# Start-up of the first block: interleaving the layer-0 scale and shift streams with the first pw1 weight tiles, per-column finishing of the modulation, and packed accumulators for pw1

A Trainium2 kernel in Tile, reviewed for correctness before it was run.

## The reference

~~~python
import jax, jax.numpy as jnp
from jax import lax
import numpy as np
D_MODEL = 2048
BATCH = 1
SEQ = 256
DEPTH = 2
N_MIXERS = 2
N_CONV_LAYERS = (DEPTH + 1) // 2
N_GLA_LAYERS = DEPTH // 2
CONV_WIDTH = 31
GLA_HEADS = 4
GLA_DK = D_MODEL // 2
GLA_DV = D_MODEL
GLA_HEAD_K = GLA_DK // GLA_HEADS
GLA_HEAD_V = GLA_DV // GLA_HEADS
GLA_GATE_RANK = 16
GLA_GATE_TAU = 16.0
GLA_CHUNK = 64
GLA_IN_WIDTH = 2 * GLA_DK + 2 * GLA_DV + GLA_GATE_RANK
D_FF = -(-8 * D_MODEL // (3 * 256)) * 256
N_MOD = 6
EPS = 1e-6
kernel_name = "hybrid_conformerconv_gla_sandwich_adaln"
def rms_norm(x, gain):
    xf = x.astype(jnp.float32)
    y = xf * lax.rsqrt(jnp.mean(xf * xf, axis=-1, keepdims=True) + EPS)
    return (y * gain.astype(jnp.float32)).astype(x.dtype)
def layer_norm(x, gain, bias):
    xf = x.astype(jnp.float32)
    mu = jnp.mean(xf, axis=-1, keepdims=True)
    xc = xf - mu
    y = xc * lax.rsqrt(jnp.mean(xc * xc, axis=-1, keepdims=True) + EPS)
    return (y * gain.astype(jnp.float32) + bias.astype(jnp.float32)).astype(x.dtype)
def conformer_conv(h, w_pw1, b_pw1, w_dw, b_dw, ln_g, ln_b, w_pw2, b_pw2):
    u = h @ w_pw1 + b_pw1
    a, g = jnp.split(u, 2, axis=-1)
    u = a * jax.nn.sigmoid(g)
    u = lax.conv_general_dilated(
        u, w_dw[:, None, :], window_strides=(1,),
        padding=((CONV_WIDTH - 1, 0),),
        dimension_numbers=("NWC", "WIO", "NWC"),
        feature_group_count=D_MODEL) + b_dw
    u = jax.nn.silu(layer_norm(u, ln_g, ln_b))
    return u @ w_pw2 + b_pw2
def gla_mixer(h, w_in, w_gate_up, b_gate, norm_g, w_out):
    bsz, L, _ = h.shape
    proj = h @ w_in
    q, k, v, r, a = jnp.split(
        proj, [GLA_DK, 2 * GLA_DK, 2 * GLA_DK + GLA_DV, 2 * GLA_DK + 2 * GLA_DV], axis=-1)
    g = jax.nn.log_sigmoid((a @ w_gate_up + b_gate).astype(jnp.float32)) / GLA_GATE_TAU
    nc = L // GLA_CHUNK
    def to_chunks(t, dh):
        t = t.astype(jnp.float32).reshape(bsz, nc, GLA_CHUNK, GLA_HEADS, dh)
        return t.transpose(1, 0, 3, 2, 4)
    qc = to_chunks(q * (GLA_HEAD_K ** -0.5), GLA_HEAD_K)
    kc = to_chunks(k, GLA_HEAD_K)
    vc = to_chunks(v, GLA_HEAD_V)
    gc = to_chunks(g, GLA_HEAD_K)
    causal = jnp.tril(jnp.ones((GLA_CHUNK, GLA_CHUNK), dtype=bool))[:, :, None]
    def step(S, inp):
        qb, kb, vb, gb = inp
        b = jnp.cumsum(gb, axis=2)
        o_inter = jnp.einsum("bhcd,bhde->bhce", qb * jnp.exp(b), S)
        diff = jnp.where(causal, b[:, :, :, None, :] - b[:, :, None, :, :], -jnp.inf)
        scores = jnp.einsum("bhid,bhjd,bhijd->bhij", qb, kb, jnp.exp(diff))
        o_intra = jnp.einsum("bhij,bhje->bhie", scores, vb)
        b_last = b[:, :, -1:, :]
        S_new = S * jnp.exp(b_last[:, :, 0, :])[..., None] + jnp.einsum(
            "bhcd,bhce->bhde", kb * jnp.exp(b_last - b), vb)
        return S_new, o_inter + o_intra
    S0 = jnp.zeros((bsz, GLA_HEADS, GLA_HEAD_K, GLA_HEAD_V), jnp.float32)
    _, o = lax.scan(step, S0, (qc, kc, vc, gc))
    o = o.transpose(1, 0, 3, 2, 4).reshape(bsz, L, GLA_HEADS, GLA_HEAD_V)
    o = rms_norm(o, norm_g.reshape(GLA_HEADS, GLA_HEAD_V))
    o = o.reshape(bsz, L, GLA_DV).astype(h.dtype) * jax.nn.silu(r)
    return o @ w_out
def swiglu_ffn(h, w_in, w_out):
    gate, up = jnp.split(h @ w_in, 2, axis=-1)
    return (jax.nn.silu(gate) * up) @ w_out
def setup_inputs(seed: int = 0) -> dict:
    key = jax.random.key(seed)
    ks = iter(jax.random.split(key, 32))
    D = D_MODEL
    def nrm(shape, scale):
        return jax.random.normal(next(ks), shape, jnp.float32) * scale
    def gain(shape):
        return 1.0 + nrm(shape, 0.02)
    return {
        "x": nrm((BATCH, SEQ, D), 1.0),
        "c": nrm((BATCH, D), 1.0),
        "w_ada": nrm((DEPTH, D, N_MOD * D), D ** -0.5),
        "b_ada": nrm((DEPTH, N_MOD * D), 0.02),
        "pre_mix_g": gain((DEPTH, D)),
        "post_mix_g": gain((DEPTH, D)),
        "pre_ffn_g": gain((DEPTH, D)),
        "post_ffn_g": gain((DEPTH, D)),
        "conv_w_pw1": nrm((N_CONV_LAYERS, D, 2 * D), D ** -0.5),
        "conv_b_pw1": nrm((N_CONV_LAYERS, 2 * D), 0.02),
        "conv_w_dw": nrm((N_CONV_LAYERS, CONV_WIDTH, D), CONV_WIDTH ** -0.5),
        "conv_b_dw": nrm((N_CONV_LAYERS, D), 0.02),
        "conv_ln_g": gain((N_CONV_LAYERS, D)),
        "conv_ln_b": nrm((N_CONV_LAYERS, D), 0.02),
        "conv_w_pw2": nrm((N_CONV_LAYERS, D, D), D ** -0.5),
        "conv_b_pw2": nrm((N_CONV_LAYERS, D), 0.02),
        "gla_w_in": nrm((N_GLA_LAYERS, D, GLA_IN_WIDTH), D ** -0.5),
        "gla_w_gate_up": nrm((N_GLA_LAYERS, GLA_GATE_RANK, GLA_DK), GLA_GATE_RANK ** -0.5),
        "gla_b_gate": nrm((N_GLA_LAYERS, GLA_DK), 0.02),
        "gla_norm_g": gain((N_GLA_LAYERS, GLA_DV)),
        "gla_w_out": nrm((N_GLA_LAYERS, GLA_DV, D), GLA_DV ** -0.5),
        "ffn_w_in": nrm((DEPTH, D, 2 * D_FF), D ** -0.5),
        "ffn_w_out": nrm((DEPTH, D_FF, D), D_FF ** -0.5),
    }
def reference(x, c, w_ada, b_ada, pre_mix_g, post_mix_g, pre_ffn_g, post_ffn_g,
              conv_w_pw1, conv_b_pw1, conv_w_dw, conv_b_dw, conv_ln_g, conv_ln_b,
              conv_w_pw2, conv_b_pw2,
              gla_w_in, gla_w_gate_up, gla_b_gate, gla_norm_g, gla_w_out,
              ffn_w_in, ffn_w_out):
    c_act = jax.nn.silu(c)
    for i in range(DEPTH):
        mod = c_act @ w_ada[i] + b_ada[i]
        sh1, sc1, gt1, sh2, sc2, gt2 = jnp.split(mod[:, None, :], N_MOD, axis=-1)
        h = rms_norm(x, pre_mix_g[i]) * (1.0 + sc1) + sh1
        j = i // N_MIXERS
        if i % N_MIXERS == 0:
            y = conformer_conv(h, conv_w_pw1[j], conv_b_pw1[j], conv_w_dw[j], conv_b_dw[j],
                               conv_ln_g[j], conv_ln_b[j], conv_w_pw2[j], conv_b_pw2[j])
        else:
            y = gla_mixer(h, gla_w_in[j], gla_w_gate_up[j], gla_b_gate[j],
                          gla_norm_g[j], gla_w_out[j])
        x = x + gt1 * rms_norm(y, post_mix_g[i])
        h = rms_norm(x, pre_ffn_g[i]) * (1.0 + sc2) + sh2
        y = swiglu_ffn(h, ffn_w_in[i], ffn_w_out[i])
        x = x + gt2 * rms_norm(y, post_ffn_g[i])
    return x
_drawn_inputs = setup_inputs
def setup_inputs(seed=0):
    import zlib
    import numpy as np
    out = dict(_drawn_inputs(seed))
    spreads = {}
    factors = {'post_mix_g': 3.116,
     'post_ffn_g': 3.977,
     'conv_b_pw1': 4.207,
     'conv_ln_g': 3.003,
     'gla_b_gate': 8.0,
     'gla_norm_g': 179.471,
     'conv_ln_b': 4.084,
     'conv_b_pw2': 2.7}
    for name, (base, spread) in spreads.items():
        noise = np.random.default_rng([zlib.crc32(name.encode()), seed]).standard_normal(out[name].shape)
        drawn = base * np.exp(spread * noise) if base else spread * noise
        out[name] = __import__('jax').numpy.asarray(drawn.astype(out[name].dtype))
    for name, factor in factors.items():
        out[name] = (out[name] * factor).astype(out[name].dtype)
    return out
~~~

## The kernel before

This version passed the check below.

Parts that the change does not touch are left out, as marked.

~~~python
from contextlib import ExitStack
import concourse.bass as bass
import concourse.tile as tile
from concourse import mybir
from concourse._compat import with_exitstack
F32 = mybir.dt.float32
F32R = mybir.dt.float32r
I8 = mybir.dt.int8
AF = mybir.ActivationFunctionType
ALU = mybir.AluOpType
PSUM = bass.MemoryType.PSUM
P = 128
D = 2048
KD = D // P
T = 256
FF = 5632
KF = FF // P
KH = KF // 2
WIDTH = 31
PAD = WIDTH - 1
HEADS = 4
DK = 1024
KK = DK // P
RANK = 16
EPS = 1e-6
HEAD = 8
TILE = 16
HALF = 8
POOL_TILES = 4
LEAD = 8
EARLY = 4
CRITICAL = 3000
PE_TAPS = {KD - 2: 4, KD - 1: 12}
TBUFS = 5
FINAL_POOL = 10
SH1, SC1, GT1, SH2, SC2, GT2 = range(6)
PE_CHUNKS = (GT1, SC2, SH2)
PW1_GROUP = 4
def block_order(obs, kt, group):
    head, rest = obs[:group], obs[group:]
    return [(ob, k) for k in range(kt) for ob in head] + [(ob, k) for ob in rest for k in range(kt)]
PW1_OBS = [ob for i in range(KD) for ob in (i, KD + i)]
AQK_OBS = [2 * KK] + [ob for h in range(HEADS) for ob in (2 * h, 2 * h + 1, KK + 2 * h, KK + 2 * h + 1)]
def ffn_in_obs(half):
    return [ob for i in range(half * KH, (half + 1) * KH) for ob in (i, KF + i)]
ORDERS = {
    "pw1": block_order(PW1_OBS, KD, PW1_GROUP),
    "pw2": block_order(list(range(KD)), KD, HEAD),
    "aqk": block_order(AQK_OBS, KD, HEAD),
    "v": [(4 * g + j, k) for g in range(4) for k in range(KD) for j in range(4)],
    "r": block_order(list(range(KD)), KD, 0),
    "wo": block_order(list(range(KD)), KD, 0),
}
for _l in range(2):
    ORDERS[f"in{_l}0"] = block_order(ffn_in_obs(0), KD, HEAD)
    ORDERS[f"in{_l}1"] = block_order(ffn_in_obs(1), KD, 0)
    for _h in range(2):
        ORDERS[f"out{_l}{_h}"] = block_order(list(range(KD)), KH, 0)
def spread(main, extra, lead=0):
    out, done = list(main[:lead]), 0
    main = main[lead:]
# ... lines 62 to 64 left out
        out.extend(extra[done:want])
        done = want
    return out
def tile_order():
    def w(name):
        return [("w", name, i) for i in range(len(ORDERS[name]) // TILE)]
    def ada(layer, *chunks):
        return [("ada", layer, c * KD + i) for c in chunks for i in range(KD)]
    def adap(*chunks):
        return [("adap", PE_CHUNKS.index(c), k) for c in chunks for k in range(KD)]
    pw1, pw2 = w("pw1"), w("pw2")
    late = adap(*PE_CHUNKS)
    order = ada(0, SC1)
    order[2:2] = [("par", 0, 0)]
    order[4:4] = [("x", 0, 0)]
    shift = ada(0, SH1)
    order += shift[:4] + pw1[:1] + shift[4:7] + pw1[1:2] + shift[7:10] + pw1[2:3] + shift[10:13] + pw1[3:4] + shift[13:]
    order += spread(pw1[PW1_GROUP:], late[:26]) + late[26:36]
    order += spread(pw2[:10], late[36:]) + pw2[10:]
    ffn0 = w("in00") + w("out00") + w("in01") + w("out01")
    scale2 = ada(1, SC2)
    order += spread(ffn0, ada(0, GT2) + ada(1, SC1, SH1, GT1) + scale2[:EARLY] + [("masks", 0, 0)], LEAD)
    order += w("aqk")
    order += spread(w("v") + w("r") + w("wo")[:10], scale2[EARLY:] + ada(1, SH2)) + w("wo")[10:]
    order += spread(w("in10") + w("out10") + w("in11"), ada(1, GT2), LEAD) + w("out11")
    return order
COLS = {}
_at = 0
for _name, _n in [
    ("pre_mix_g", 2 * KD), ("post_mix_g", 2 * KD), ("pre_ffn_g", 2 * KD), ("post_ffn_g", 2 * KD),
    ("conv_b_pw1", 2 * KD), ("conv_b_dw", KD), ("conv_ln_g", KD), ("conv_ln_b", KD), ("conv_b_pw2", KD),
    ("gla_norm_g", KD), ("gla_b_gate", KK), ("b_ada", 2 * 6 * KD),
]:
    COLS[_name] = (_at, _n)
    _at += _n
NCOLS = _at
@with_exitstack
def trunk(ctx: ExitStack, tc: tile.TileContext, a: dict, out: bass.AP):
    nc = tc.nc
    const = ctx.enter_context(tc.tile_pool(name="const", bufs=1))
    rawp = ctx.enter_context(tc.tile_pool(name="rawp", bufs=6))
    hip = ctx.enter_context(tc.tile_pool(name="hip", bufs=3))
    lop = ctx.enter_context(tc.tile_pool(name="lop", bufs=3))
    tmp = ctx.enter_context(tc.tile_pool(name="tmp", bufs=2))
    ps = ctx.enter_context(tc.tile_pool(name="ps", bufs=4, space=PSUM))
    ps2 = ctx.enter_context(tc.tile_pool(name="ps2", bufs=1, space=PSUM))
    ones = const.tile([P, P], F32, tag="ones", name="ones")
    nc.vector.memset(ones, 1.0)
    crow = rawp.tile([P, D], F32, tag="raw", name="crow")
    nc.sync.dma_start(out=crow[:1, :], in_=a["c"])
    pre = ExitStack()
    early = pre.enter_context(tc.tile_pool(name="early", bufs=1))
    ccol = early.tile([P, KD], F32, tag="ccol", name="ccol")
    nc.sync.dma_start(out=ccol, in_=a["ccol"])
    cc = early.tile([P, KD, 32], F32, tag="cc", name="cc")
    ident = const.tile([P, P], F32, tag="ident", name="ident")
    x = const.tile([P, KD, T], F32, tag="x", name="x")
    par = const.tile([P, NCOLS], F32, tag="par", name="par")
    masks = const.tile([P, 8, P], I8, tag="masks", name="masks")
    cb = const.tile([P, D], F32, tag="cb", name="cb")
    for j in range(4):
        s = slice(j * 512, (j + 1) * 512)
        pc = ps.tile([P, 512], F32, tag="mm", name=f"cb{j}")
# ... lines 128 to 131 left out
    quad = early.tile([P, 4], F32, tag="quad", name="quad")
# ... lines 133 to 135 left out
    def col(name, i):
        return par[:, COLS[name][0] + i : COLS[name][0] + i + 1]
    def cols(name, i, n):
        return par[:, COLS[name][0] + i : COLS[name][0] + i + n]
    inv_d = const.tile([P, 1], F32, tag="inv_d", name="inv_d")
    nc.vector.memset(inv_d, 1.0 / D)
    two_d = const.tile([P, 1], F32, tag="two_d", name="two_d")
    nc.vector.memset(two_d, 2.0 / D)
    inv_e = const.tile([P, 1], F32, tag="inv_e", name="inv_e")
    nc.vector.memset(inv_e, HEADS / D)
    mhalf = const.tile([P, 2], F32, tag="mhalf", name="mhalf")
    nc.vector.memset(mhalf, -0.5)
    mod = const.tile([P, 2 * 6 * KD], F32, tag="mod", name="mod")
    der = const.tile([P, 8, KD], F32, tag="der", name="der")
    h = const.tile([P, KD, 2, T], F32R, tag="h", name="h")
    h_hi, h_lo = h[:, :, 0, :], h[:, :, 1, :]
    y = const.tile([P, KD, T], F32, tag="y", name="y")
    s_y = const.tile([P, T], F32, tag="s_y", name="s_y")
    s_z = const.tile([P, T], F32, tag="s_z", name="s_z")
    s_xz = const.tile([P, T], F32, tag="s_xz", name="s_xz")
    s_xx = const.tile([P, T], F32, tag="s_xx", name="s_xx")
    order = tile_order()
    ahead = 3
    state = {"next": 0, "emitted": 0, "used": 0}
    halves = {}
    waiting = []
    gate = []
    ends = {}
    last_lo = []
    def modcol(layer, n, k=1):
        at = layer * 6 * KD + n
        return mod[:, at : at + k]
    def chunk_done(layer, chunk):
        m = modcol(layer, chunk * KD, KD)
        kinds = {SC1: (0, "pre_mix_g"), GT1: (1, "post_mix_g"), SC2: (2, "pre_ffn_g"), GT2: (3, "post_ffn_g")}
        if chunk in kinds:
            kind, g = kinds[chunk]
            nc.vector.scalar_tensor_tensor(
                out=der[:, layer * 4 + kind, :], in0=m, scalar=1.0 if kind in (0, 2) else 0.0,
                in1=cols(g, layer * KD, KD), op0=ALU.add, op1=ALU.mult,
            )
    rows = {}
    def ada_rows(raw, n, k):
        if k == 0:
            rows[n] = ps2.tile([P, 512], F32, tag="ss", name=f"ada{n}")
        for j in range(4):
            nc.tensor.matmul(
                rows[n][32 * j : 32 * j + 32, :], cc[:, k, :], raw[:, j * 512 : (j + 1) * 512],
                start=k == 0, stop=k == KD - 1,
            )
        if k < KD - 1:
            return
        got = rows.pop(n)
        flat = rawp.tile([P, TILE * P], F32, tag="raw", name=f"flat{n}")[:, :512]
        nc.scalar.copy(flat, got)
        pc = ps2.tile([P, 512], F32, tag="ss", name=f"adac{n}")[:, :KD].rearrange("p (j s) -> p s j", j=4)
        for s in range(4):
            nc.tensor.matmul(pc[:, s, :], flat[:, s * P : (s + 1) * P], quad, start=True, stop=True)
        chunk = PE_CHUNKS[n]
        nc.vector.tensor_tensor(
            out=modcol(0, chunk * KD, KD).rearrange("p (j s) -> p j s", j=4), in0=pc.rearrange("p s j -> p j s"), in1=cols("b_ada", chunk * KD, KD).rearrange("p (j s) -> p j s", j=4),
            op=ALU.add
        )
        chunk_done(0, chunk)
    def run_waiting(upto):
        while waiting and waiting[0][0] <= upto:
            waiting.pop(0)[1]()
    def pump_one():
        kind, name, i = order[state["next"]]
        state["next"] += 1
        if kind == "x":
            nc.sync.dma_start(out=x, in_=a["x"])
            return
        if kind == "par":
            nc.sync.dma_start(out=par, in_=a["par"])
            nc.sync.dma_start(out=ident, in_=a["ident"])
            return
        raw = rawp.tile([P, TILE * P], F32, tag="raw", name=f"raw{state['next']}")
        if kind == "masks":
            mv = raw[:, : 8 * P].rearrange("p (m n) -> p m n", m=8)
            nc.sync.dma_start(out=mv, in_=a["masks"])
            nc.vector.tensor_copy(masks, mv)
            return
        if kind == "adap":
            nc.sync.dma_start(out=raw, in_=a["w_ada_d"][name, i])
            waiting.append((state["emitted"], lambda: ada_rows(raw, name, i)))
            return
        if kind == "ada":
            nc.sync.dma_start(out=raw, in_=a["w_ada"][name, i])
            with tc.issue_after(last_lo[0]) if last_lo else ExitStack():
                nc.vector.scalar_tensor_tensor(
                    out=raw, in0=raw, scalar=1.0, in1=cb, op0=ALU.mult, op1=ALU.mult, accum_out=modcol(name, i)
                )
            if i % KD == KD - 1 or (name, i // KD) == (0, SH1):
                first = i if i // KD == SH1 and name == 0 else i - KD + 1
                m = modcol(name, first, i + 1 - first)
                nc.vector.tensor_tensor(
                    out=m, in0=m, in1=cols("b_ada", name * 6 * KD + first, i + 1 - first), op=ALU.add
                )
                if i % KD == KD - 1:
                    chunk_done(name, i // KD)
            if (name, i // KD) == (0, SH1):
                modulate(i % KD, rbx, 0, 0, SH1)
            return
        nc.sync.dma_start(out=raw, in_=a[name][i])
        on_pool = name == "pw1" or (name == "pw2" and 1 <= i < POOL_TILES) or (name in ("in00", "in10", "aqk") and i < POOL_TILES)
        eng = nc.gpsimd if on_pool else nc.vector
        for j in range(2):
            part = raw[:, j * HALF * P : (j + 1) * HALF * P]
            hi = hip.tile([P, HALF * P], F32R, tag="hi", name=f"hi{state['emitted']}")
            lo = lop.tile([P, HALF * P], F32R, tag="lo", name=f"lo{state['emitted']}")
            nc.scalar.copy(hi, part)
            done = eng.tensor_tensor(out=lo, in0=part, in1=hi.bitcast(F32), op=ALU.subtract)
            last_lo[:] = [] if on_pool else [done.ins]
            halves[state["emitted"]] = (hi, lo)
            state["emitted"] += 1
    def pump(upto):
        while state["emitted"] <= upto and state["next"] < len(order):
            if len(waiting) > 2:
                waiting.pop(0)[1]()
            pump_one()
    def next_half():
        i = state["used"]
        state["used"] += 1
        pump(i + ahead)
        run_waiting(i)
        return halves.pop(i)
    def product(name, kts, act, on_done, step=None, narrow=(), join=True, packed=0):
        live = {}
        seats = {}
        for ob, _ in ORDERS[name][:packed]:
            seats.setdefault(ob, divmod(len(seats), 2))
        banks, finished = {}, {}
# ... lines 269 to 272 left out
        def packed_block(ob, k, w_hi, w_lo, x_hi, x_lo):
            bank, half = seats[ob]
            if bank not in banks:
                banks[bank] = ps.tile([P, 512], F32, tag="mm", name=f"{name}_pair{bank}")
            acc = banks[bank][:, half * T : (half + 1) * T]
            opens, closes = k == 0 and half == 0, k == kts - 1
            nc.tensor.matmul(acc, w_hi, x_hi, start=opens, stop=False, skip_group_check=True)
            nc.tensor.matmul(acc, w_hi, x_lo, start=False, stop=False, skip_group_check=True)
# ... lines 281 to 287 left out
        for idx, (ob, k) in enumerate(ORDERS[name]):
# ... lines 289 to 296 left out
            if ob not in live:
                live[ob] = [ps.tile([P, 512], F32, tag="mm", name=f"{name}_{ob}"), 0]
            acc, n = live[ob]
            end = n == kts - 1
            if ob in narrow:
                nc.tensor.matmul(acc[:, :T], w_hi[:, s], x_hi, start=n == 0, stop=False)
                nc.tensor.matmul(acc[:, :T], w_hi[:, s], x_lo, start=False, stop=False)
            else:
                nc.tensor.matmul(
                    acc, w_hi[:, s], pair.rearrange("p a b -> p (a b)"), start=n == 0, stop=end, skip_group_check=True
                )
            nc.tensor.matmul(
                acc[:, :T], w_lo[:, s], x_hi, start=False, stop=end, skip_group_check=ob not in narrow
            )
            live[ob][1] = n + 1
            if end:
                live.pop(ob)
                done(ob, acc[:, :T] if ob in narrow else joined(ob, acc) if join else acc)
    def h_act(k):
        return h[:, k, :, :]
    def add_halves(dst, acc):
        nc.scalar.copy(dst, acc[:, T:])
        nc.vector.tensor_tensor(out=dst, in0=acc[:, :T], in1=dst, op=ALU.add)
    def joined(ob, acc):
        t = tmp.tile([P, T], F32, tag="t", name=f"join{state['used']}_{ob}", bufs=TBUFS)
        add_halves(t, acc)
        return t
    def sum_sq(ssp, sq, w, first, last):
        for t in range(2):
            nc.tensor.matmul(
                ssp[:, t : t + 1], sq[:, t * P : (t + 1) * P], w,
                start=first and t == 0, stop=last, skip_group_check=True,
            )
    def new_ss(name):
        return ps2.tile([P, 512], F32, tag="ss", name=name)
    def power(src, name):
        r = tmp.tile([P, 2], F32, tag="r1", name=f"{name}_r1", bufs=4)
        nc.gpsimd.tensor_tensor(out=r, in0=src, in1=mhalf, op=ALU.pow)
        return r
    def spread_one(r, name):
        dg = tmp.tile([P, 2, P], F32, tag="dg", name=f"{name}_dg", bufs=2)
        nc.vector.tensor_tensor(
            out=dg,
            in0=ident.unsqueeze(1).to_broadcast([P, 2, P]),
            in1=r.unsqueeze(2).to_broadcast([P, 2, P]),
            op=ALU.mult,
        )
        return dg.rearrange("p a b -> p (a b)")
    def spread_tokens(rs, name):
        rb = ps2.tile([P, 512], F32, tag="rb", name=f"{name}_rb")[:, : len(rs) * T]
# ... lines 347 to 349 left out
    def rstd(ssp, name):
        r0 = tmp.tile([P, 2], F32, tag="r0", name=f"{name}_r0", bufs=4)
        nc.vector.tensor_scalar(out=r0, in0=ssp, scalar1=EPS, scalar2=None, op0=ALU.add)
        return spread_tokens([power(r0, name)], name)
    def new_sq(name):
        return tmp.tile([P, T], F32, tag="sq", name=name, bufs=3)
# ... lines 356 to 358 left out
    def modulate(k, rb, layer, kind, chunk):
        t = tmp.tile([P, T], F32, tag="t", name=f"mt{layer}{kind}{k}", bufs=TBUFS)
        sh = modcol(layer, chunk * KD + k)
        nc.vector.scalar_tensor_tensor(
            out=t, in0=x[:, k, :], scalar=der[:, layer * 4 + kind, k : k + 1], in1=rb, op0=ALU.mult, op1=ALU.mult
        )
        nc.scalar.activation(out=h_hi[:, k, :], in_=t, func=AF.Identity, bias=sh)
        return nc.vector.scalar_tensor_tensor(
            out=h_lo[:, k, :], in0=t, scalar=sh, in1=h_hi[:, k, :].bitcast(F32), op0=ALU.add, op1=ALU.subtract
        )
    def grow(total, term, first):
        if first:
            nc.vector.tensor_copy(total, term)
        else:
            nc.vector.tensor_tensor(out=total, in0=total, in1=term, op=ALU.add)
    def square_into(total, src, name, first, **kw):
        if first:
            nc.scalar.activation(out=total, in_=src, func=AF.Square, **kw)
            return
        sq = new_sq(name)
        nc.scalar.activation(out=sq, in_=src, func=AF.Square, **kw)
        nc.vector.tensor_tensor(out=total, in0=total, in1=sq, op=ALU.add)
    def gather_x(ob, name):
        with tc.issue_after(gate[0]) if gate else ExitStack():
            square_into(s_xx, x[:, ob, :], f"{name}_x{ob}", ob == 0)
    def gather(ob, name, yo, **kw):
        with ExitStack() as stack:
            gather_on(stack, ob, name, yo, **kw)
    def gather_on(stack, ob, name, yo, **kw):
        z = y[:, ob, :]
        aa = der[:, kw.pop("kind"), ob : ob + 1]
        last = ob == KD - 1
        bias = {k: v for k, v in kw.items() if k == "bias"}
        if last:
            stack.enter_context(tc.high_priority(offset=CRITICAL))
            ends["y"] = new_sq(f"{name}_y{ob}")
            nc.scalar.activation(out=ends["y"], in_=yo, func=AF.Square, **bias)
        else:
            square_into(s_y, yo, f"{name}_y{ob}", ob == 0, **bias)
        nc.vector.tensor_scalar(
            out=z, in0=yo, scalar1=kw.get("bias", 0.0), scalar2=aa, op0=ALU.add, op1=ALU.mult
        )
        if kw.get("last"):
            return
        if ob == 0:
            nc.vector.tensor_tensor(out=s_xz, in0=z, in1=x[:, ob, :], op=ALU.mult)
        else:
            t = tmp.tile([P, T], F32, tag="t", name=f"{name}_xz{ob}", bufs=TBUFS)
            nc.vector.tensor_tensor(out=t, in0=z, in1=x[:, ob, :], op=ALU.mult)
            if last:
                ends["xz"] = t
                ends["z"] = new_sq(f"{name}_z{ob}")
                nc.scalar.square(ends["z"], z)
                return
            nc.vector.tensor_tensor(out=s_xz, in0=s_xz, in1=t, op=ALU.add)
        square_into(s_z, z, f"{name}_z{ob}", ob == 0)
    def junction(name, layer, kind, chunk):
        my = new_ss(f"{name}_my")[:, :2]
        sum_sq(my, s_y, inv_d, True, False)
        mm = ps.tile([P, 512], F32, tag="mm", name=f"{name}_m")[:, :6]
# ... lines 419 to 424 left out
        r0 = tmp.tile([P, 2], F32, tag="r0", name=f"{name}_r0", bufs=4)
        nc.vector.tensor_scalar(out=r0, in0=my, scalar1=EPS, scalar2=None, op0=ALU.add)
        ry = power(r0, f"{name}y")
        m = tmp.tile([P, 6], F32, tag="m", name=f"{name}_ms", bufs=1)
        nc.vector.tensor_copy(m, mm)
        rb = ps2.tile([P, 512], F32, tag="rb", name=f"{name}_rb")
        nc.tensor.matmul(rb[:, :T], ones, spread_one(ry, f"{name}y"), start=True, stop=True)
        e = tmp.tile([P, 2], F32, tag="r0", name=f"{name}_e", bufs=4)
        nc.vector.tensor_tensor(out=e, in0=m[:, 4:6], in1=ry, op=ALU.mult)
        nc.vector.tensor_tensor(out=e, in0=e, in1=m[:, 2:4], op=ALU.add)
        nc.vector.tensor_tensor(out=e, in0=e, in1=ry, op=ALU.mult)
        nc.vector.tensor_tensor(out=e, in0=e, in1=m[:, :2], op=ALU.add)
        nc.vector.tensor_scalar(out=e, in0=e, scalar1=0.0, scalar2=EPS, op0=ALU.max, op1=ALU.add)
        rx = power(e, f"{name}x")
        def renew(k, n):
            yv, xv = y[:, k : k + n, :], x[:, k : k + n, :]
            nc.vector.tensor_tensor(
                out=yv, in0=yv, in1=rb[:, :T].unsqueeze(1).to_broadcast([P, n, T]), op=ALU.mult
            )
            nc.vector.tensor_tensor(out=xv, in0=xv, in1=yv, op=ALU.add)
        renew(0, 1)
        nc.tensor.matmul(rb[:, T:], ones, spread_one(rx, f"{name}x"), start=True, stop=True)
        pump(state["used"])
        run_waiting(state["used"])
        renew(1, 1)
        for k in range(KD):
            end = modulate(k, rb[:, T:], layer, kind, chunk)
            if k % 2 == 0 and k + 2 < KD:
                renew(k + 2, 2)
        gate[:] = [end.ins]
    ssx = None
    pump(-1)
    while order[state["next"]][0] != "w" and order[state["next"]] != ("ada", 0, SH1 * KD):
        pump_one()
    ssx = new_ss("ssx")[:, :2]
    for k in range(KD):
        sq = new_sq(f"x_sq{k}")
        nc.scalar.square(sq, x[:, k, :])
        sum_sq(ssx, sq, inv_d, k == 0, k == KD - 1)
    rbx = rstd(ssx, "nx")
    with tc.tile_pool(name="conv", bufs=1) as cv:
        dw = cv.tile([P, KD, WIDTH], F32, tag="dw", name="dw")
        nc.sync.dma_start(out=dw, in_=a["dw"])
        uc = cv.tile([P, KD, T], F32, tag="uc", name="uc")
        up = [cv.tile([P, PAD + T], F32, tag=f"up{i}", name=f"up{i}") for i in range(4)]
        for u in up:
            nc.vector.memset(u[:, :PAD], 0.0)
        w128 = cv.tile([P, P], F32, tag="w128", name="w128")
        nc.vector.memset(w128, 1.0 / P)
        base = cv.tile([P, T], F32, tag="base", name="base")
        stat = {}
        first = {}
        later = []
        mean_w = cv.tile([P, 32], F32, tag="mean_w", name="mean_w")
        nc.vector.memset(mean_w, 1.0 / D)
        pick = cv.tile([P, 2], F32, tag="pick", name="pick")
# ... lines 481 to 484 left out
        for b, n in PE_TAPS.items():
            diags[b] = cv.tile([P, n, P], F32, tag=f"diag{b}", name=f"diag{b}")
            for w in range(n):
                nc.scalar.activation(out=diags[b][:, w, :], in_=ident, func=AF.Copy, scale=dw[:, b, w : w + 1])
        def conv_stats(b):
            if b == 0:
                pb = ps2.tile([P, 512], F32, tag="rb", name="pbase")[:, :T]
# ... lines 492 to 497 left out
        def conv_sums(b):
            if b == 0:
                stat["ps"] = ps2.tile([P, 512], F32, tag="rb", name="lstat")[:, :T]
# ... lines 501 to 505 left out
        def conv_done(ob, acc):
            b = ob % KD
            if ob < KD:
                xa = cv.tile([P, T], F32, tag="xa", name=f"xa{b}", bufs=2)
                nc.scalar.activation(out=xa, in_=acc, func=AF.Identity, bias=col("conv_b_pw1", b))
                first[b] = xa
                return
            xa = first.pop(b)
            sg = cv.tile([P, T], F32, tag="sg", name=f"sg{b}", bufs=2)
            nc.scalar.activation(out=sg, in_=acc, func=AF.Sigmoid, bias=col("conv_b_pw1", ob))
            u = up[b % 4]
            (nc.vector if b < 2 else nc.gpsimd).tensor_tensor(out=u[:, PAD:], in0=xa, in1=sg, op=ALU.mult)
            ca = ps2.tile([P, 512], F32, tag="acc", name=f"ca{b}", bufs=2)[:, :T]
            bias = col("conv_b_dw", b)
            pe_taps = PE_TAPS.get(b, 0)
            if pe_taps:
                last = b == KD - 1
                with tc.high_priority(offset=CRITICAL) if last else ExitStack():
                    pt = ps.tile([P, 512], F32, tag="mm", name=f"pt{b}")[:, :T]
# ... lines 525 to 527 left out
                    if last:
                        parts.append(ps.tile([P, 512], F32, tag="mm", name=f"cb{b}")[:, :T])
                    n = len(parts)
                    for w in range(pe_taps, WIDTH):
                        o, cw = parts[w % n], dw[:, b, w : w + 1]
                        if w < pe_taps + n:
                            nc.scalar.activation(
                                out=o, in_=u[:, w : w + T], func=AF.Identity, scale=cw,
                                bias=bias if w == pe_taps else 0.0,
                            )
                        else:
                            nc.vector.scalar_tensor_tensor(
                                out=o, in0=u[:, w : w + T], scalar=cw, in1=o, op0=ALU.mult, op1=ALU.add
                            )
                with tc.high_priority(offset=CRITICAL):
                    nc.vector.tensor_tensor(out=uc[:, b, :], in0=pt, in1=base, op=ALU.subtract)
                    for o in parts:
                        nc.vector.tensor_tensor(out=uc[:, b, :], in0=o, in1=uc[:, b, :], op=ALU.add)
                    conv_stats(b)
                later.append(b)
                return
            for w in range(WIDTH):
                cw = dw[:, b, w : w + 1]
                if w == 0 and b < 2:
                    nc.vector.tensor_scalar(
                        out=ca, in0=u[:, w : w + T], scalar1=cw, scalar2=bias, op0=ALU.mult, op1=ALU.add
                    )
                elif w == 0:
                    nc.scalar.activation(out=ca, in_=u[:, w : w + T], func=AF.Identity, scale=cw, bias=bias)
                else:
                    nc.vector.scalar_tensor_tensor(
                        out=ca, in0=u[:, w : w + T], scalar=cw, in1=ca, op0=ALU.mult, op1=ALU.add
                    )
            nc.scalar.copy(uc[:, b, :], ca)
            conv_stats(b)
            later.append(b)
            if len(later) > 2:
                conv_sums(later.pop(0))
        product("pw1", KD, h_act, conv_done, narrow=range(2 * KD))
        run_waiting(state["used"])
        while order[state["next"]][0] == "adap":
            pump_one()
            if len(waiting) > 2:
                waiting.pop(0)[1]()
        run_waiting(state["used"])
        with tc.high_priority(offset=CRITICAL):
            for b in later:
                conv_sums(b)
            flat = new_sq("l_flat")
            nc.vector.tensor_copy(flat, stat["ps"])
            pm = ps2.tile([P, 512], F32, tag="rb", name="l_pm")[:, :4]
# ... lines 579 to 582 left out
        m = tmp.tile([P, 2, 2], F32, tag="lm", name="lm", bufs=1)
        nc.vector.tensor_copy(m, pm.rearrange("p (t q) -> p q t", t=2))
        v = tmp.tile([P, 2], F32, tag="r0", name="l_v", bufs=4)
        nc.vector.tensor_tensor(out=v, in0=m[:, 0, :], in1=m[:, 0, :], op=ALU.mult)
        nc.vector.tensor_tensor(out=v, in0=m[:, 1, :], in1=v, op=ALU.subtract)
        nc.vector.tensor_scalar(out=v, in0=v, scalar1=0.0, scalar2=EPS, op0=ALU.max, op1=ALU.add)
        rl = power(v, "nl")
        mr = tmp.tile([P, 2], F32, tag="r0", name="l_mr", bufs=4)
        nc.vector.scalar_tensor_tensor(out=mr, in0=m[:, 0, :], scalar=-1.0, in1=rl, op0=ALU.mult, op1=ALU.mult)
        both = spread_tokens([rl, mr], "nl")
        for k in range(KD):
            g = col("conv_ln_g", k)
            t = tmp.tile([P, T], F32, tag="t", name=f"lt{k}", bufs=TBUFS)
            nc.vector.scalar_tensor_tensor(
                out=t, in0=uc[:, k, :], scalar=g, in1=both[:, :T], op0=ALU.mult, op1=ALU.mult
            )
            nc.vector.scalar_tensor_tensor(out=t, in0=both[:, T:], scalar=g, in1=t, op0=ALU.mult, op1=ALU.add)
            nc.scalar.activation(out=t, in_=t, func=AF.Silu, bias=col("conv_ln_b", k))
            split(t, h_hi[:, k, :], h_lo[:, k, :])
        def pw2_done(ob, acc):
            gather_x(ob, "p")
            gather(ob, "p", acc, kind=1, bias=col("conv_b_pw2", ob))
        product("pw2", KD, h_act, pw2_done, narrow=(KD - 1,), packed=HEAD * KD)
    def ffn(layer):
        with tc.tile_pool(name=f"ffn{layer}", bufs=1) as fp:
            m = fp.tile([P, KH, 2, T], F32R, tag="m", name=f"m{layer}")
            for half in range(2):
                gates = {}
                def in_done(ob, acc):
                    if ob < KF:
                        direct = half == 0 and ob < HEAD // 2
                        g = tmp.tile([P, T], F32, tag="t", name=f"gate{layer}_{ob}", bufs=TBUFS) if direct else acc
                        nc.scalar.activation(out=g, in_=acc, func=AF.Silu)
# ... lines 616 to 618 left out
                    g = gates.pop(i)
                    nc.vector.tensor_tensor(out=g, in0=acc, in1=g, op=ALU.mult)
                    split(g, m[:, i - half * KH, 0, :], m[:, i - half * KH, 1, :])
                product(f"in{layer}{half}", KD, h_act, in_done, packed=0 if half else HEAD * KD)
                def out_done(ob, acc):
                    yo = y[:, ob, :]
                    if half == 0:
                        add_halves(yo, acc)
                        if layer == 0:
                            gather_x(ob, f"f{layer}")
                        return
                    nc.vector.tensor_tensor(out=yo, in0=acc[:, :T], in1=yo, op=ALU.add)
                    if ob != KD - 1:
                        nc.vector.tensor_tensor(out=yo, in0=acc[:, T:], in1=yo, op=ALU.add)
                    gather(ob, f"f{layer}", yo, kind=4 * layer + 3, last=layer == 1)
                product(f"out{layer}{half}", KH, lambda k: m[:, k, :, :], out_done, narrow=(KD - 1,) if half else (), join=False)
    pre.close()
    junction("j0", 0, 2, SH2)
    ffn(0)
    junction("j1", 1, 0, SH1)
    with tc.tile_pool(name="gla", bufs=1) as gp:
        sc0 = gp.tile([P, HEADS, T], F32, tag="sc0", name="sc0")
        sc1 = gp.tile([P, HEADS, P], F32, tag="sc1", name="sc1")
# ... lines 642 to 644 left out
        with tc.tile_pool(name="scores", bufs=1) as sp:
            wgu = sp.tile([RANK, DK], F32, tag="wgu", name="wgu")
            nc.sync.dma_start(out=wgu, in_=a["wgu"])
            at = sp.tile([P, T], F32, tag="at", name="at")
            bc = sp.tile([P, KK, T], F32, tag="bc", name="bc")
            gm = y[:, :KK, :]
            keep = sp.tile([P, T], F32, tag="keep", name="keep")
            nc.gpsimd.memset(keep, 1.0)
            work = []
            def gates():
                nc.scalar.preload_act_table_set("natural_log_exp_and_others")
                for j in range(KK):
                    z = ps2.tile([P, 512], F32, tag="acc", name=f"z{j}", bufs=2)[:, :T]
# ... lines 658 to 660 left out
                    nc.vector.tensor_scalar(
                        out=gm[:, j, :], in0=z, scalar1=bg, scalar2=0.0, op0=ALU.add, op1=ALU.min
                    )
                nc.scalar.activation(out=bc, in_=bc, func=AF.Exp, scale=-1.0)
                nc.scalar.activation(out=bc, in_=bc, func=AF.Ln, bias=1.0)
                nc.vector.tensor_tensor(out=gm, in0=gm, in1=bc, op=ALU.subtract)
                for j in range(KK):
                    nc.vector.tensor_tensor_scan(
                        out=bc[:, j, :], data0=keep, data1=gm[:, j, :], initial=0.0, op0=ALU.mult, op1=ALU.add
                    )
            qk = {}
            def level(h, s):
# ... lines 673 to 675 left out
                e = sp.tile([P, 2, T], F32, tag="e", name=f"e{h}_{s}", bufs=3)
# ... lines 677 to 680 left out
                for w, sgn, m in ((slice(0, s), -1.0, k), (slice(s, 2 * s), 1.0, q)):
                    nc.scalar.activation(out=ev[:, :, w], in_=ev[:, :, w], func=AF.Exp, scale=sgn / 16.0)
                    mv = m.rearrange("p k (m s) -> p (k m) s", s=2 * s)
                    nc.vector.tensor_tensor(out=ev[:, :, w], in0=ev[:, :, w], in1=mv[:, :, w], op=ALU.mult)
                sps = ps2.tile([P, 512], F32, tag="acc", name=f"s{h}_{s}", bufs=2)
                if s == P:
# ... lines 687 to 698 left out
            def diagonal(h):
                q, k = qk[h]
                sps = ps2.tile([P, 512], F32, tag="acc", name=f"s{h}_0", bufs=2)
                merge(h, sps, k, q, 7)
            def aqk_done(ob, acc):
# ... lines 704 to 708 left out
                if h not in qk:
                    qk[h] = [
                        sp.tile([P, 2, T], F32, tag=tag, name=f"{tag}{h}", bufs=HEADS) for tag in ("q", "k")
                    ]
                which = ob // KK
                nc.scalar.activation(
                    out=qk[h][which][:, ob % 2, :], in_=acc, func=AF.Copy, scale=1.0 if which else 0.0625
                )
                if which and ob % 2:
                    work.extend((h, s) for s in (128, 64, 32, 16, 8, 4, 2, 1, 0))
            def step(n=1):
                for _ in range(n):
                    if work:
                        h, s = work.pop(0)
                        if s:
                            level(h, s)
                        else:
                            diagonal(h)
            product("aqk", KD, h_act, aqk_done, step, narrow=range(2 * KK + 1), packed=HEAD * KD)
            accs = {}
            for idx, (ob, k) in enumerate(ORDERS["v"]):
# ... lines 730 to 734 left out
                if k == 0:
                    accs = [ps.tile([P, 512], F32, tag="mm", name=f"v{g}_{t}") for t in range(2)]
# ... lines 737 to 748 left out
        with tc.tile_pool(name="og", bufs=1) as op:
            oo = op.tile([P, KD, 2, T], F32R, tag="oo", name="oo")
            on = {}
            def attend(h):
                ssp = new_ss(f"sso{h}")[:, :2]
                o = [op.tile([P, T], F32, tag="o", name=f"o{h}{j}", bufs=6) for j in range(4)]
                for j in range(4):
                    e = slice((4 * h + j) * P, (4 * h + j + 1) * P)
                    po = ps2.tile([P, 512], F32, tag="acc", name=f"po{h}{j}", bufs=2)[:, :T]
# ... lines 758 to 764 left out
                for j in range(4):
                    nc.vector.scalar_tensor_tensor(
                        out=o[j], in0=o[j], scalar=col("gla_norm_g", 4 * h + j), in1=rbo,
                        op0=ALU.mult, op1=ALU.mult,
                    )
                on[h] = o
            def r_done(ob, acc):
                sr = tmp.tile([P, T], F32, tag="t", name=f"sr{ob}", bufs=TBUFS)
                nc.scalar.activation(out=sr, in_=acc, func=AF.Silu)
                nc.vector.tensor_tensor(out=sr, in0=sr, in1=on[ob // 4][ob % 4], op=ALU.mult)
                gather_x(ob, "w")
                split(sr, oo[:, ob, 0, :], oo[:, ob, 1, :])
# ... lines 777 to 789 left out
    rs = tmp.tile([P, T], F32, tag="t", name="end_rs", bufs=TBUFS)
# ... lines 791 to 800 left out
def kernel(**inputs):
# ... lines 802 to 848 left out
    for name, v in arr.items():
        arrays[f"in_{name}_dram"] = v
        aps[name] = nc.dram_tensor(f"in_{name}_dram", v.shape, mybir.dt.from_np(v.dtype), kind="ExternalInput").ap()
    out = nc.dram_tensor("out_0_dram", (P, KD, T), F32, kind="ExternalOutput").ap()
# ... lines 853 to 858 left out
~~~

## The change

The change starts the first convolution matmul earlier. Scale and shift columns of layer 0 are streamed in pairs between pw1 weight tiles, and each column is finished on its own: bias added, gain folded into `der`, and that block of `h` modulated. Eight pw1 output blocks now share the head of the product, packed two to a PSUM bank, so each weight tile covers two contraction blocks as soon as those blocks of `h` exist.

~~~diff
--- before.py
+++ after.py
@@ -34,18 +34,17 @@
 TBUFS = 5
 FINAL_POOL = 10
 SH1, SC1, GT1, SH2, SC2, GT2 = range(6)
 PE_CHUNKS = (GT1, SC2, SH2)
-PW1_GROUP = 4
 def block_order(obs, kt, group):
     head, rest = obs[:group], obs[group:]
     return [(ob, k) for k in range(kt) for ob in head] + [(ob, k) for ob in rest for k in range(kt)]
 PW1_OBS = [ob for i in range(KD) for ob in (i, KD + i)]
 AQK_OBS = [2 * KK] + [ob for h in range(HEADS) for ob in (2 * h, 2 * h + 1, KK + 2 * h, KK + 2 * h + 1)]
 def ffn_in_obs(half):
     return [ob for i in range(half * KH, (half + 1) * KH) for ob in (i, KF + i)]
 ORDERS = {
-    "pw1": block_order(PW1_OBS, KD, PW1_GROUP),
+    "pw1": block_order(PW1_OBS, KD, HEAD),
     "pw2": block_order(list(range(KD)), KD, HEAD),
     "aqk": block_order(AQK_OBS, KD, HEAD),
     "v": [(4 * g + j, k) for g in range(4) for k in range(KD) for j in range(4)],
     "r": block_order(list(range(KD)), KD, 0),
@@ -73,14 +72,15 @@
     def adap(*chunks):
         return [("adap", PE_CHUNKS.index(c), k) for c in chunks for k in range(KD)]
     pw1, pw2 = w("pw1"), w("pw2")
     late = adap(*PE_CHUNKS)
-    order = ada(0, SC1)
-    order[2:2] = [("par", 0, 0)]
-    order[4:4] = [("x", 0, 0)]
-    shift = ada(0, SH1)
-    order += shift[:4] + pw1[:1] + shift[4:7] + pw1[1:2] + shift[7:10] + pw1[2:3] + shift[10:13] + pw1[3:4] + shift[13:]
-    order += spread(pw1[PW1_GROUP:], late[:26]) + late[26:36]
+    scale, shift = ada(0, SC1), ada(0, SH1)
+    order = [("x", 0, 0), scale[0], ("par", 0, 0), shift[0]]
+    for i in range(HEAD):
+        order += [scale[2 * i + 1], shift[2 * i + 1]]
+        order += [scale[2 * i + 2], shift[2 * i + 2]] if 2 * i + 2 < KD else []
+        order += [pw1[i]]
+    order += spread(pw1[HEAD:], late[:26]) + late[26:36]
     order += spread(pw2[:10], late[36:]) + pw2[10:]
     ffn0 = w("in00") + w("out00") + w("in01") + w("out01")
     scale2 = ada(1, SC2)
     order += spread(ffn0, ada(0, GT2) + ada(1, SC1, SH1, GT1) + scale2[:EARLY] + [("masks", 0, 0)], LEAD)
@@ -164,16 +164,16 @@
     last_lo = []
     def modcol(layer, n, k=1):
         at = layer * 6 * KD + n
         return mod[:, at : at + k]
-    def chunk_done(layer, chunk):
-        m = modcol(layer, chunk * KD, KD)
+    def chunk_done(layer, chunk, first=0, n=KD):
+        m = modcol(layer, chunk * KD + first, n)
         kinds = {SC1: (0, "pre_mix_g"), GT1: (1, "post_mix_g"), SC2: (2, "pre_ffn_g"), GT2: (3, "post_ffn_g")}
         if chunk in kinds:
             kind, g = kinds[chunk]
             nc.vector.scalar_tensor_tensor(
-                out=der[:, layer * 4 + kind, :], in0=m, scalar=1.0 if kind in (0, 2) else 0.0,
-                in1=cols(g, layer * KD, KD), op0=ALU.add, op1=ALU.mult,
+                out=der[:, layer * 4 + kind, first : first + n], in0=m, scalar=1.0 if kind in (0, 2) else 0.0,
+                in1=cols(g, layer * KD + first, n), op0=ALU.add, op1=ALU.mult,
             )
     rows = {}
     def ada_rows(raw, n, k):
         if k == 0:
@@ -225,18 +225,19 @@
             with tc.issue_after(last_lo[0]) if last_lo else ExitStack():
                 nc.vector.scalar_tensor_tensor(
                     out=raw, in0=raw, scalar=1.0, in1=cb, op0=ALU.mult, op1=ALU.mult, accum_out=modcol(name, i)
                 )
-            if i % KD == KD - 1 or (name, i // KD) == (0, SH1):
-                first = i if i // KD == SH1 and name == 0 else i - KD + 1
-                m = modcol(name, first, i + 1 - first)
+            chunk, k = divmod(i, KD)
+            single = name == 0 and chunk in (SC1, SH1)
+            if single or k == KD - 1:
+                first = k if single else 0
+                m = modcol(name, chunk * KD + first, k + 1 - first)
                 nc.vector.tensor_tensor(
-                    out=m, in0=m, in1=cols("b_ada", name * 6 * KD + first, i + 1 - first), op=ALU.add
+                    out=m, in0=m, in1=cols("b_ada", (name * 6 + chunk) * KD + first, k + 1 - first), op=ALU.add
                 )
-                if i % KD == KD - 1:
-                    chunk_done(name, i // KD)
-            if (name, i // KD) == (0, SH1):
-                modulate(i % KD, rbx, 0, 0, SH1)
+                chunk_done(name, chunk, first, k + 1 - first)
+            if name == 0 and chunk == SH1:
+                modulate(k, rbx, 0, 0, SH1)
             return
         nc.sync.dma_start(out=raw, in_=a[name][i])
         on_pool = name == "pw1" or (name == "pw2" and 1 <= i < POOL_TILES) or (name in ("in00", "in10", "aqk") and i < POOL_TILES)
         eng = nc.gpsimd if on_pool else nc.vector
@@ -452,10 +453,9 @@
             if k % 2 == 0 and k + 2 < KD:
                 renew(k + 2, 2)
         gate[:] = [end.ins]
     ssx = None
-    pump(-1)
-    while order[state["next"]][0] != "w" and order[state["next"]] != ("ada", 0, SH1 * KD):
+    while order[state["next"]] != ("ada", 0, SH1 * KD):
         pump_one()
     ssx = new_ss("ssx")[:, :2]
     for k in range(KD):
         sq = new_sq(f"x_sq{k}")
@@ -562,9 +562,9 @@
             conv_stats(b)
             later.append(b)
             if len(later) > 2:
                 conv_sums(later.pop(0))
-        product("pw1", KD, h_act, conv_done, narrow=range(2 * KD))
+        product("pw1", KD, h_act, conv_done, narrow=range(2 * KD), packed=HEAD * KD)
         run_waiting(state["used"])
         while order[state["next"]][0] == "adap":
             pump_one()
             if len(waiting) > 2:
~~~

## The check

The check is the build for the chip, then a run in the instruction-level simulator with its race detector on. The run must end, and the outputs must be finite and agree with the reference within bounds. The ways it can end:

A. it passes
B. a data race: two accesses to the same memory (SBUF, PSUM or DRAM) that nothing orders, a PSUM bank conflict among them
C. a semaphore race: a wait that different increments can meet, or an increment or clear that is not ordered with a wait and can change what the wait sees
D. deadlock or hang: instructions wait on each other for ever, whether the build finds the cycle, the simulator stops, or the run times out
E. NaN or inf turns up in an output or on the way
F. wrong values: finite, but they differ from the reference by more than the check allows
G. a read of memory that was never written or still holds another tile's data, or an access out of bounds
H. the build refuses the kernel: no space, an operand or instruction that the hardware rules do not allow, or a check of the builder such as low-precision accumulation
I. the chip stops the program with an error

## The review, before the run

**Order of the first transfers, the least trusted place.** The stream now begins `order = [("x", 0, 0), scale[0], ("par", 0, 0), shift[0]]`. The start-up loop, `while order[state["next"]] != ("ada", 0, SH1 * KD)`, therefore pumps x, then `("ada", 0, 16)`, then par.

Trace the second trip with name = 0 and i = 16. `chunk, k = divmod(i, KD)` gives (1, 0). `single = name == 0 and chunk in (SC1, SH1)` is true, so the finishing code runs at once.

- It emits the add with `in1=cols("b_ada", (name * 6 + chunk) * KD + first, k + 1 - first)`, which is a one-column slice of `par`.
- `chunk_done(0, SC1, 0, 1)` then reads `cols("pre_mix_g", 0, 1)`, also in `par`.

The only visible write of `par` is `nc.sync.dma_start(out=par, in_=a["par"])`, in the pump step after this one. The removed `pump(-1)` emitted nothing (`0 <= -1` is false), so it never loaded `par` either.

Dependencies follow the order in which the code issues accesses. The add has no earlier writer to wait for. The later DMA is at most held behind the read as write-after-read, so no semaphore can repair this.

The old code was safe. It also put par after some scale tiles, but it added the SC1 bias only at `i % KD == KD - 1`, long after par. The new per-column finish moved the first use to column 0 without moving par ahead of it.

If the read is let through, `par` holds NaN. That reaches `mod` column 16, `der[:, 0, 0:1]`, `h` block 0 and then every pw1 output. The likeliest first report is the unwritten read itself.

**Other early reads.** `x` is pumped first, before the `x_sq` loop. `ident` arrives with par, before `rstd(ssx, "nx")` needs it. `shift[0]` follows par, and its bias read is sound. Every later scale column is sound too.

**h against weight tiles.** Eight head blocks make each 16-block tile cover k = 2i and 2i+1. `scale[2i+1]` and `shift[2i+1]` precede `pw1[i]`, and the even pair comes one trip earlier. Each `modulate(k, ...)` is issued before the matmul that reads that k. The guard `2 * i + 2 < KD` leaves exactly 16 columns of each stream.

**PSUM.** Eight packed blocks take four `mm` banks, and `ps` has `bufs=4`. Head channels are 0 to 3, so the `PE_TAPS` blocks 14 and 15 ask for no extra `mm` bank while the pairs are live. `opens = k == 0 and half == 0` sets the start flag once per bank. The second half then overwrites on cleared bits, as the Trainium skill's "PSUM — Partial Sum Buffer" page describes. pw2 and aqk already use this path.

**The rb bank.** `rbx` holds the single `rb` slot until `modulate(15)`. `shift[15]` precedes `pw1[7]`, and `pbase` is first taken in `conv_done` after k = 15, so the reuse is ordered.

**Conv buffers.** PW1_OBS alternates value and gate, so `xa` with two buffers suits pairs finishing together. Four `up` tiles cover b = 0 to 3.

**Column arithmetic.** For layer 1 and GT2, first = 0 and n = 16 reproduce the old slices. The narrowed `der` and gain slices agree in width.

**Stream length.** pw1 has 512/16 = 32 tiles. Eight are interleaved and `pw1[HEAD:]` supplies the other 24. The raw pool and the `waiting` limit are used as before.

**Numerics.** The same three partial products are summed. Only accumulator placement and order change.

Chances: A 5%, B 1%, C 1%, D 5%, E 14%, F 2%, G 66%, H 5%, I 1%.

Forecast: G

## The result

The version read memory that it had not written, or went out of bounds.

~~~text
RuntimeError: Attempt to read data for sbuf tensor par_88 (id: 12) accessed memory that's uninitialized
~~~

## The repair

A later version passed the same check. Against the failing version:

~~~diff
--- before.py
+++ after.py
@@ -68,19 +68,19 @@
     def w(name):
         return [("w", name, i) for i in range(len(ORDERS[name]) // TILE)]
     def ada(layer, *chunks):
         return [("ada", layer, c * KD + i) for c in chunks for i in range(KD)]
     def adap(*chunks):
         return [("adap", PE_CHUNKS.index(c), k) for c in chunks for k in range(KD)]
     pw1, pw2 = w("pw1"), w("pw2")
     late = adap(*PE_CHUNKS)
     scale, shift = ada(0, SC1), ada(0, SH1)
-    order = [("x", 0, 0), scale[0], ("par", 0, 0), shift[0]]
+    order = [("par", 0, 0), scale[0], ("x", 0, 0), shift[0]]
     for i in range(HEAD):
         order += [scale[2 * i + 1], shift[2 * i + 1]]
         order += [scale[2 * i + 2], shift[2 * i + 2]] if 2 * i + 2 < KD else []
         order += [pw1[i]]
     order += spread(pw1[HEAD:], late[:26]) + late[26:36]
     order += spread(pw2[:10], late[36:]) + pw2[10:]
     ffn0 = w("in00") + w("out00") + w("in01") + w("out01")
     scale2 = ada(1, SC2)
     order += spread(ffn0, ada(0, GT2) + ada(1, SC1, SH1, GT1) + scale2[:EARLY] + [("masks", 0, 0)], LEAD)
~~~

## Why

**The fault.** Two parts of the change meet badly. The first is the new opening of the stream:

`order = [("x", 0, 0), scale[0], ("par", 0, 0), shift[0]]`

The second is the per-column finish in `pump_one`:

`single = name == 0 and chunk in (SC1, SH1)`
`if single or k == KD - 1:`

**The order of events.** The start-up loop `while order[state["next"]] != ("ada", 0, SH1 * KD):` calls `pump_one()` three times.

- Trip 1 issues the DMA into `x`.
- Trip 2 takes `scale[0]`, which is `("ada", 0, 16)`. It issues the weight DMA and the multiply with `accum_out=modcol(name, i)`. Then `divmod(16, 16)` gives chunk 1, which is SC1, and k = 0, so `single` is true. The bias add is issued with `in1=cols("b_ada", (name * 6 + chunk) * KD + first, k + 1 - first)`, and `chunk_done` follows with `in1=cols(g, layer * KD + first, n)`. Both operands are columns of `par`.
- Trip 3 issues `nc.sync.dma_start(out=par, in_=a["par"])`.

Both reads therefore precede the only visible write of `par` in code order. Tile derives its semaphores from the accesses already recorded. When the add is recorded, `par` has no writer to wait for. The later DMA can only be ordered after the reads. The simulator reports the read: `sbuf tensor par_88 (id: 12) accessed memory that's uninitialized`.

**Why the earlier version was sound.** There the opening ran `scale[0]`, `scale[1]`, par, `scale[2]`, x and so on. Par also came after a scale tile, but SC1 had its bias added only at `i % KD == KD - 1`. That was in the step of the last scale column, long after the DMA of `par`.

**The repair.** One line changes:

`order = [("par", 0, 0), scale[0], ("x", 0, 0), shift[0]]`

The DMA into `par` is now issued in trip 1. The add in trip 2 has a recorded writer and waits for it. This is a cure: the operands hold their real values, and the version with this line passed the same check.

Moving `x` to trip 3 is harmless. Its first visible reader is the `x_sq` loop, which is issued after the start-up loop ends. The par step also loads `ident`, which now merely arrives earlier.

**What needed no mending.** These are the same in the failing and the repaired version, and none of them puts the first read of `par` before its DMA: the group size in `"pw1": block_order(PW1_OBS, KD, HEAD)`, the argument `packed=HEAD * KD`, the narrowed slices in `chunk_done`, and the interleaving loop over `range(HEAD)`. The removed `pump(-1)` emitted nothing, since `0 <= -1` is false.

**Not settled.** The message names the tensor but no instruction. Code order points to the bias add, because `chunk_done` reads the `mod` column that the add writes. What values would have come out had the read been let through was not run.

## On a chip

By the code, yes: the add and `chunk_done` would take whatever bytes lay in those columns of `par`, and the DMA issued after them could not mend it, so `mod` column 16, `der[:, 0, 0:1]` and block 0 of `h` would be wrong, unless those bytes happened to be the right ones, and block 0 of `h` feeds every pw1 output. That rests on the order of issue in the code. Nothing shown says what SBUF holds at that point on a chip, and it was not run there.

## The review in hindsight

The review named the fault and its letter. The deciding step was to walk the start-up loop trip by trip with real indices: i = 16 gives chunk 1 and k = 0, `single` is true, and the add reads a column of `par` one pump step before its DMA. It then compared this with the old code and saw that par had been late there too, and that the first use had now moved ahead of it.

It also kept G apart from a race. No missing wait was at issue, since the only write stood after the read in code order, and it put the unwritten read ahead of NaN as the first report. The places it called safe (packed banks, `h` against weight tiles, the `rb` slot) are unchanged in the repaired version, which passed. No real flaw shows in the reasoning.

## What to carry to other kernels

When a computation is moved from the end of a loop to every trip, list each operand it reads and find that operand's first write in the new order, starting with trip zero. A load that was early enough for the old first use may be too late for the new one, even if the load itself hardly moved. Automatic dependency tracking orders a read after writes that the code has already issued; it does not bring a later load forward.
